# A change to a kernel

A Trainium2 kernel in Tile. Each change is traced through the code before it is run; then its result is given, and at the end why.

## The inputs

From the reference program:

~~~python
D_MODEL = 1024
BATCH = 1
SEQ = 512
DEPTH = 2
DA_HEADS = 4
DA_QK_DIM = 64
DA_V_DIM = 2 * DA_QK_DIM
DA_QK_WIDTH = DA_HEADS * 2 * DA_QK_DIM
DA_WIDTH = DA_HEADS * DA_V_DIM
ROPE_THETA = 500000.0
ROT_DIM = DA_QK_DIM // 4
Q_BLOCK = 128
HG_HEADS = 4
HG_K_DIM = 128
HG_V_DIM = 128
HG_K_WIDTH = HG_HEADS * HG_K_DIM
HG_V_WIDTH = HG_HEADS * HG_V_DIM
HG_CHUNK = 64
FFN_HIDDEN = -(-8 * D_MODEL // (3 * 256)) * 256
NORM_EPS = 1e-6
IN_SIZES = (DA_QK_WIDTH, DA_QK_WIDTH, DA_WIDTH,
            HG_K_WIDTH, HG_K_WIDTH, HG_K_WIDTH, HG_V_WIDTH, HG_V_WIDTH,
            D_MODEL, D_MODEL)
IN_WIDTH = sum(IN_SIZES)
kernel_name = "hybrid_diffattn_hgrn2_gated_encoder"
_drawn_inputs = setup_inputs
def setup_inputs(seed: int = 0) -> dict:
    key = jax.random.key(seed)
    ks = jax.random.split(key, 18)
    nrm = jax.random.normal
    f32 = jnp.float32
    x = nrm(ks[0], (BATCH, SEQ, D_MODEL), f32)
    offset = jax.random.randint(ks[1], (BATCH, 1), 0, 1024, dtype=jnp.int32)
    positions = offset + jnp.arange(SEQ, dtype=jnp.int32)[None, :]
    w_in = nrm(ks[2], (DEPTH, D_MODEL, IN_WIDTH), f32) * D_MODEL ** -0.5
    da_lambda = nrm(ks[3], (DEPTH, 4, DA_QK_DIM), f32) * 0.1
    da_norm = 1.0 + 0.02 * nrm(ks[4], (DEPTH, DA_WIDTH), f32)
    hg_lb_logits = 0.5 * nrm(ks[5], (2, DEPTH, HG_K_WIDTH), f32)
    hg_norm = 1.0 + 0.02 * nrm(ks[6], (DEPTH, HG_V_WIDTH), f32)
    w_a = nrm(ks[7], (DEPTH, DA_WIDTH, D_MODEL), f32) * DA_WIDTH ** -0.5
    w_b = nrm(ks[8], (DEPTH, HG_V_WIDTH, D_MODEL), f32) * HG_V_WIDTH ** -0.5
    w_o = nrm(ks[9], (DEPTH, D_MODEL, D_MODEL), f32) * D_MODEL ** -0.5
    attn_norm = 1.0 + 0.02 * nrm(ks[10], (DEPTH, D_MODEL), f32)
    ffn_norm = 1.0 + 0.02 * nrm(ks[11], (DEPTH, D_MODEL), f32)
    w_gate = nrm(ks[12], (DEPTH, D_MODEL, FFN_HIDDEN), f32) * D_MODEL ** -0.5
    w_up = nrm(ks[13], (DEPTH, D_MODEL, FFN_HIDDEN), f32) * D_MODEL ** -0.5
    w_down = nrm(ks[14], (DEPTH, FFN_HIDDEN, D_MODEL), f32) * FFN_HIDDEN ** -0.5
    final_norm = 1.0 + 0.02 * nrm(ks[15], (D_MODEL,), f32)
    return {"x": x, "positions": positions, "w_in": w_in, "da_lambda": da_lambda,
            "da_norm": da_norm, "hg_lb_logits": hg_lb_logits, "hg_norm": hg_norm,
            "w_a": w_a, "w_b": w_b, "w_o": w_o, "attn_norm": attn_norm,
            "ffn_norm": ffn_norm, "w_gate": w_gate, "w_up": w_up, "w_down": w_down,
            "final_norm": final_norm}
def setup_inputs(seed=0):
    import zlib
    import numpy as np
    out = dict(_drawn_inputs(seed))
    spreads = {}
    factors = {'da_norm': 4.741, 'hg_norm': 6.614, 'ffn_norm': 2.972, 'final_norm': 2.865}
    for name, (base, spread) in spreads.items():
        noise = np.random.default_rng([zlib.crc32(name.encode()), seed]).standard_normal(out[name].shape)
        drawn = base * np.exp(spread * noise) if base else spread * noise
        out[name] = __import__('jax').numpy.asarray(drawn.astype(out[name].dtype))
    for name, factor in factors.items():
        out[name] = (out[name] * factor).astype(out[name].dtype)
    return out
~~~

## The kernel

This version passes the check below.

~~~python
import math
from contextlib import ExitStack
import concourse.bass as bass
import concourse.tile as tile
from concourse import mybir
from concourse.masks import make_identity
from concourse._compat import with_exitstack
F32 = mybir.dt.float32
F32R = mybir.dt.float32r
I32 = mybir.dt.int32
I8 = mybir.dt.int8
AF = mybir.ActivationFunctionType
ALU = mybir.AluOpType
AX = mybir.AxisListType
PSUM = bass.MemoryType.PSUM
P = 128
D = 1024
DC = D // P
T = 512
TC = T // P
LAYERS = 2
HEADS = 4
FFN = 2816
FC = FFN // P
EPS = 1e-6
THETA = 500000.0
ROT = 16
FAC = 4
A_Q, A_K, A_V, B_Q, B_FF, B_FB, B_I, B_G, G_A, G_B = (
    0, 512, 1024, 1536, 2048, 2560, 3072, 3584, 4096, 5120)
V_ATT, V_FFN, V_DA, V_HG, V_LB = 0, 16, 32, 40, 48
def _bits(x, n):
    m, e = math.frexp(x)
    return math.ldexp(math.floor(m * (1 << n)), e - n)
@with_exitstack
def kernel_body(
    ctx: ExitStack,
    tc: tile.TileContext,
    x: bass.AP,
    small: bass.AP,
    positions: bass.AP,
    w_in: bass.AP,
    da_lambda: bass.AP,
    w_a: bass.AP,
    w_b: bass.AP,
    w_o: bass.AP,
    w_gate: bass.AP,
    w_up: bass.AP,
    w_down: bass.AP,
    final_norm: bass.AP,
    out: bass.AP,
):
    nc = tc.nc
    PE, DVE, ACT, POOL = nc.tensor, nc.vector, nc.scalar, nc.gpsimd
    load = nc.sync.dma_start
    urgent = tc.high_priority
    def act(o, i, func, bias=None, scale=None, accum=None):
        kw = {}
        if bias is not None:
            kw["bias"] = bias
        if scale is not None:
            kw["scale"] = scale
        if accum is not None:
            kw["accum_out"] = accum
        return ACT.activation(o, i, func, **kw)
    def tt(o, a, b, op):
        return DVE.tensor_tensor(o, a, b, op)
    def stt(o, a, s, b, op0, op1):
        return DVE.scalar_tensor_tensor(o, a, s, b, op0, op1)
    def tsc(o, a, s1, s2, op0, op1=None):
        if op1 is None:
            return DVE.tensor_scalar(o, a, s1, None, op0)
        return DVE.tensor_scalar(o, a, s1, s2, op0, op1)
    def split_act(src, hi, lo):
        return ACT.copy(hi, src), tt(lo, src, hi.bitcast(F32), ALU.subtract)
    def behind(ins, other):
        tc.add_manual_dep(ins.ins, other.ins.name,
                          mybir.DependencyInfo(mybir.DependencyClass.NoSync, mybir.DependencyReason.DATA),
                          reason="keep the tensor engine from waiting")
    cp = ctx.enter_context(tc.tile_pool(name="const", bufs=1))
    wp = ctx.enter_context(tc.tile_pool(name="wraw", bufs=2))
    hp = ctx.enter_context(tc.tile_pool(name="wsplit", bufs=3))
    pm = ctx.enter_context(tc.tile_pool(name="pmain", bufs=4, space=PSUM))
    pside = ctx.enter_context(tc.tile_pool(name="pside", bufs=4, space=PSUM))
    sm = ctx.enter_context(tc.tile_pool(name="small", bufs=2))
    def bank(name="s"):
        return pside.tile([P, T], F32, tag="s", name=name)
    def mbank(name="m"):
        return pm.tile([P, T], F32, tag="m", name=name)
    ident = cp.tile([P, P], F32, name="ident")
    make_identity(nc, ident)
    ones = cp.tile([P, P], F32, name="ones")
    DVE.memset(ones, 1.0)
    ones_r = cp.tile([P, P], F32R, name="ones_r")
    DVE.tensor_copy(ones_r, ones)
    eps = cp.tile([P, 1], F32, name="eps")
    DVE.memset(eps, EPS)
    one = cp.tile([P, 1], F32, name="one")
    DVE.memset(one, 1.0)
    seg = cp.tile([P, 8 * 65], F32, name="seg")
    DVE.memset(seg, 1.0)
    DVE.memset(seg.rearrange("p (b c) -> p b c", c=65)[:, :, 0:1], 0.0)
    masks = cp.tile([P, 5, P], I8, name="masks")
    vecs = cp.tile([P, 64], F32, name="vecs")
    cos = cp.tile([P, TC, 8], F32, name="cos")
    sin = cp.tile([P, TC, 8], F32, name="sin")
    dcoef = cp.tile([P, LAYERS, 2], F32, name="dcoef")
    lbt = cp.tile([P, 8], F32, name="lbt")
    ln1m = cp.tile([P, 8], F32, name="ln1m")
    dgain = cp.tile([P, 8], F32, name="dgain")
    xT = cp.tile([P, DC, T], F32, name="xT")
    hh = cp.tile([P, DC, T], F32R, tag="hh", name="hh")
    hl = cp.tile([P, DC, T], F32R, tag="hl", name="hl")
    rbc = cp.tile([P, T], F32, name="rbc")
    rcol = cp.tile([P, TC], F32, name="rcol")
    rcol8 = cp.tile([P, TC], F32, name="rcol8")
    sacc = cp.tile([P, T], F32, name="sacc")
    ready = {}
    def normed(src, c, gain):
        hi = act(hh[:, c, :], src, AF.Copy, scale=gain)
        return hi, stt(hl[:, c, :], src, gain, hh[:, c, :].bitcast(F32), ALU.mult, ALU.subtract)
    def squares(c, first):
        if first:
            act(sacc, xT[:, c, :], AF.Square)
        else:
            sq = sm.tile([P, T], F32, tag="sq", name="sq")
            act(sq, xT[:, c, :], AF.Square)
            tt(sacc, sacc, sq, ALU.add)
    def absorb(c, gain, first):
        normed(xT[:, c, :], c, gain)
        squares(c, first)
    def rsqrt_mean(o, ps, n):
        act(o, ps, AF.Ln, bias=eps, scale=1.0 / n)
        return act(o, o, AF.Exp, scale=-0.5)
    def row_scale(cols):
        sh = sm.tile([P, T], F32R, tag="sqh", name="sqh", bufs=1)
        sl = sm.tile([P, T], F32R, tag="sql", name="sql", bufs=1)
        _, mark = split_act(sacc, sh, sl)
        ps = bank("ssx")
        behind(PE.matmul(ps, ones_r, sh, start=True, stop=False), mark)
        PE.matmul(ps, ones_r, sl, start=False, stop=True)
        done = rsqrt_mean(rbc, ps, D)
        if cols:
            pt = bank("rt")
            for i in range(TC):
                PE.transpose(pt[:, i * P:(i + 1) * P], rbc[:, i * P:(i + 1) * P], ident)
            DVE.tensor_copy(rcol, pt.rearrange("p (i c) -> p i c", c=P)[:, :, 0])
            tsc(rcol8, rcol, 0.125, None, ALU.mult)
        return done
    def wload(src):
        _, k, c = src.shape
        raw = wp.tile([P, 2048], F32, tag="raw", name="raw")
        v = raw[:, :k * c].rearrange("p (k c) -> p k c", c=c)
        load(v, src)
        return v
    def wsplit(v):
        _, k, c = v.shape
        hi = hp.tile([P, 1024], F32R, tag="hi", name="hi")[:, :k * c].rearrange("p (k c) -> p k c", c=c)
        lo = hp.tile([P, 1024], F32R, tag="lo", name="lo")[:, :k * c].rearrange("p (k c) -> p k c", c=c)
        split_act(v, hi, lo)
        return hi, lo
    def rows(w, k0, nk, c0, n):
        return w[k0 * P:(k0 + nk) * P, c0:c0 + n].rearrange("(k p) c -> p k c", p=P)
    def mm3(ps, lh, ll, rh, rl, start, stop):
        PE.matmul(ps, lh, rh, start=start, stop=False)
        PE.matmul(ps, lh, rl, start=False, stop=False)
        PE.matmul(ps, ll, rh, start=False, stop=stop)
    def project_fm(w, cols, evac, k=DC, ah=None, al=None):
        ah = hh if ah is None else ah
        al = hl if al is None else al
        width = 2048 // k
        i = 0
        while i < len(cols):
            n = 1
            parts = ready.pop(cols[i], None)
            if parts is None:
                while n * P < width and i + n < len(cols) and cols[i + n] == cols[i] + n * P:
                    n += 1
                with urgent():
                    raw = wload(rows(w, 0, k, cols[i], n * P))
            for j in range(n):
                with urgent():
                    wh, wl = parts or wsplit(raw[:, :, j * P:(j + 1) * P])
                ps = mbank()
                for c in range(k):
                    mm3(ps, wh[:, c, :], wl[:, c, :], ah[:, c, :], al[:, c, :], c == 0, c == k - 1)
                with urgent():
                    evac(i + j, ps)
            i += n
    def project_tm(w, c0, evac):
        ps = [mbank() for _ in range(TC)]
        for g in range(2):
            with urgent():
                raw = wload(rows(w, 4 * g, 4, c0, 512))
            for s in range(2):
                with urgent():
                    wh, wl = wsplit(raw[:, 2 * s:2 * s + 2, :])
                for t in range(TC):
                    for j in range(2):
                        c = 4 * g + 2 * s + j
                        tok = slice(t * P, (t + 1) * P)
                        mm3(ps[t], hh[:, c, tok], hl[:, c, tok], wh[:, j, :], wl[:, j, :],
                            c == 0, c == DC - 1)
        for t in range(TC):
            with urgent():
                evac(t, ps[t])
    lnexp = ACT.preload_act_table_set("natural_log_exp_and_others")
    for j in range(5):
        b = 1 << j
        m = masks[:, j, :]
        POOL.memset(m, 1)
        POOL.affine_select(out=m, in_=m, pattern=[[-b, P // b], [0, b]], base=0, channel_multiplier=1,
                           compare_op=ALU.is_ge, fill=0)
        POOL.affine_select(out=m, in_=m, pattern=[[b, P // b], [0, b]], base=b - 1, channel_multiplier=-1,
                           compare_op=ALU.is_ge, fill=0)
    with tc.tile_pool(name="init", bufs=1, reuse_waits="tile") as ip:
        posi = ip.tile([P, TC], I32, name="posi")
        lam = ip.tile([P, 512], F32, name="lam")
        chunks = lambda c, n: load(xT[:, c:c + n, :], x[c * P:(c + n) * P, :].rearrange("(c p) t -> p c t", p=P))
        scale = lambda c, n: norms.extend(normed(xT[:, i, :], i, vecs[:, V_ATT + i:V_ATT + i + 1])
                                          for i in range(c, c + n))
        norms = []
        with urgent():
            ACT.dma_start(vecs, small)
            first = [wp.tile([P, 2048], F32, tag="raw", name="raw")[:, :DC * P].rearrange("p (k c) -> p k c", c=P)
                     for _ in range(2)]
            chunks(0, 1)
            load(first[0][:, 0:4, :], rows(w_in[0], 0, 4, B_FF + 0 * P, P))
            load(first[0][:, 4:8, :], rows(w_in[0], 4, 4, B_FF + 0 * P, P))
            chunks(1, 2)
            chunks(3, 2)
            load(first[1][:, 0:8, :], rows(w_in[0], 0, 8, B_FF + 1 * P, P))
            chunks(5, 3)
            load(posi, positions.rearrange("o (c p) -> p (o c)", p=P))
        load(lam, da_lambda.rearrange("l a b -> (l a b)").unsqueeze(0).to_broadcast([P, 512]))
        with urgent():
            for i in range(2):
                ready[B_FF + i * P] = [hp.tile([P, 1024], F32R, tag=tag, name=tag).rearrange("p (k c) -> p k c", c=P)
                                       for tag in ("hi", "lo")]
            def split(i, k0, n):
                hi, lo = ready[B_FF + i * P]
                k = slice(k0, k0 + n)
                norms.append(split_act(first[i][:, k, :], hi[:, k, :], lo[:, k, :]))
            split(0, 0, 4)
            scale(0, 1)
            scale(1, 1)
            split(0, 4, 4)
            scale(2, 2)
            split(1, 0, 4)
            scale(4, 2)
            split(1, 4, 4)
            scale(6, 2)
            for a, b in zip(norms, norms[1:]):
                for j in range(2):
                    behind(b[j], a[j])
        with tc.issue_after(norms[-1][1].ins):
            for c in range(DC):
                squares(c, c == 0)
        with tc.issue_after(norms[-1][1].ins):
            lv = lam.rearrange("p (g j e) -> p g j e", j=2, e=64)
            lp = ip.tile([P, 4, 64], F32, name="lp")
            tt(lp, lv[:, :, 0, :], lv[:, :, 1, :], ALU.mult)
            ls = ip.tile([P, 4], F32, name="ls")
            DVE.tensor_reduce(ls, lp, AX.X, ALU.add)
            act(ls, ls, AF.Exp)
            for l in range(LAYERS):
                lam_init = 0.8 - 0.6 * math.exp(-0.3 * l)
                DVE.memset(dcoef[:, l, 0:1], 1.0)
                tt(dcoef[:, l, 1:2], ls[:, 2 * l + 1:2 * l + 2], ls[:, 2 * l:2 * l + 1], ALU.subtract)
                tsc(dcoef[:, l, 1:2], dcoef[:, l, 1:2], -lam_init, None, ALU.add)
                tsc(dgain[:, 4 * l:4 * l + 4], vecs[:, V_DA + 4 * l:V_DA + 4 * l + 4],
                    1.0 - lam_init, None, ALU.mult)
            lg = vecs[:, V_LB:V_LB + 16].rearrange("p (d l h) -> p d l h", d=2, l=2)
            sme = ip.tile([P, 2, 2, 4], F32, name="sme")
            smx = ip.tile([P, 2, 4], F32, name="smx")
            tt(smx, lg[:, :, 0, :], lg[:, :, 1, :], ALU.max)
            for l in range(2):
                tt(sme[:, :, l, :], lg[:, :, l, :], smx, ALU.subtract)
            sme_f = sme.rearrange("p d l h -> p (d l h)")
            act(sme_f, sme_f, AF.Exp)
            tt(smx, sme[:, :, 0, :], sme[:, :, 1, :], ALU.add)
            smx_f = smx.rearrange("p d h -> p (d h)")
            DVE.reciprocal(smx_f, smx_f)
            for l in range(2):
                tt(sme[:, :, l, :], sme[:, :, l, :], smx, ALU.mult)
            lbv = lbt.rearrange("p (d h) -> p d h", d=2)
            tt(lbv, sme[:, :, 0, :], sme[:, :, 1, :], ALU.add)
            tt(lbv, lbv, sme[:, :, 0, :], ALU.subtract)
            act(ln1m, lbt, AF.Ln, bias=one, scale=-1.0)
            scaled_in = row_scale(True)
            sins = []
            invf = ip.tile([P, 8], F32, name="invf")
            for i in range(8):
                DVE.memset(invf[:, i:i + 1], THETA ** (-2.0 * i / ROT))
            posf = ip.tile([P, TC], F32, name="posf")
            DVE.tensor_copy(posf, posi)
            ang = ip.tile([P, TC, 8], F32, name="ang")
            tt(ang, posf.unsqueeze(2).to_broadcast([P, TC, 8]),
               invf.unsqueeze(1).to_broadcast([P, TC, 8]), ALU.mult)
            ang = ang.rearrange("p a b -> p (a b)")
            magic = 1.5 * 2.0 ** 23
            tau = 2.0 * math.pi
            c1 = _bits(tau, 8)
            c2 = _bits(tau - c1, 8)
            c3 = _bits(tau - c1 - c2, 8)
            c4 = tau - c1 - c2 - c3
            lim = 3.1415925
            for dst, quarter in ((sin, 0.0), (cos, 0.25)):
                n = ip.tile([P, 32], F32, tag="n", name="n")
                nh = ip.tile([P, 32], F32, tag="nh", name="nh")
                r = ip.tile([P, 32], F32, tag="r", name="r")
                tsc(n, ang, 1.0 / tau, quarter, ALU.mult, ALU.add)
                tsc(n, n, magic, None, ALU.add)
                tsc(n, n, -magic, None, ALU.add)
                tsc(nh, n, 1.0 / 256, magic, ALU.mult, ALU.add)
                tsc(nh, nh, -magic, 256.0, ALU.add, ALU.mult)
                tt(n, n, nh, ALU.subtract)
                stt(r, nh, -c1, ang, ALU.mult, ALU.add)
                for part, c in ((n, c1), (nh, c2), (n, c2), (nh, c3), (n, c3), (nh, c4), (n, c4)):
                    stt(r, part, -c, r, ALU.mult, ALU.add)
                if quarter:
                    tsc(r, r, 0.5 * math.pi, None, ALU.add)
                tsc(r, r, lim, -lim, ALU.min, ALU.max)
                with tc.issue_after(scaled_in.ins):
                    sins.append(act(dst.rearrange("p a b -> p (a b)"), r, AF.Sin))
            with tc.issue_after(sins[-1].ins):
                lnexp = ACT.preload_act_table_set("natural_log_exp_and_others")
    def sigmoid(v):
        act(v, v, AF.Exp, scale=-1.0)
        act(v, v, AF.Ln, bias=one)
        return act(v, v, AF.Exp, scale=-1.0)
    def head_squares(ps):
        sq = sm.tile([P, T], F32, tag="sq", name="hsq")
        act(sq, ps, AF.Square)
        sh = sm.tile([P, T], F32R, tag="sqh", name="sqh", bufs=1)
        sl = sm.tile([P, T], F32R, tag="sql", name="sql", bufs=1)
        first = ACT.copy(sh, sq)
        tt(sl, sq, sh.bitcast(F32), ALU.subtract)
        return (ps, sq, sh, sl), first
    def head_norm(ps, sq, sh, sl, gain, mark):
        ss = bank("hss")
        mm = PE.matmul(ss, ones_r, sh, start=True, stop=False)
        if mark is not None:
            behind(mm, mark)
        PE.matmul(ss, ones_r, sl, start=False, stop=True)
        rsqrt_mean(sq, ss, P)
        stt(sq, ps, gain, sq, ALU.mult, ALU.mult)
        return sq
    def hgrn_head(l, h, q, z, sg, vB, oh, ol, hgp):
        flat = lambda v: v.rearrange("p d c -> p (d c)")
        blocks = lambda v: v.rearrange("p (b c) -> p b c", c=64)
        lk = hgp.tile([P, 2, T], F32, tag="lk", name="lk")
        cum = hgp.tile([P, 2, 8, 65], F32, tag="cum", name="cum")
        DVE.memset(cum[:, :, :, 0:1], 0.0)
        g16 = cum.rearrange("p d b c -> p (d b) c")[:, :, 1:65]
        lk16, z16 = blocks(flat(lk)), blocks(flat(z))
        act(lk, z, AF.Abs)
        act(lk, lk, AF.Exp, scale=-1.0)
        act(lk, lk, AF.Ln, bias=one)
        if l == 0:
            stt(g16, z16, 0.0, lk16, ALU.min, ALU.subtract)
            tt(lk16, g16, z16, ALU.subtract)
        else:
            stt(flat(lk), flat(z), 0.0, flat(lk), ALU.min, ALU.subtract)
            for d in range(2):
                col = slice(4 * d + h, 4 * d + h + 1)
                tsc(lk[:, d, :], lk[:, d, :], ln1m[:, col], None, ALU.add)
            act(g16, lk16, AF.Exp)
            for d in range(2):
                col = slice(4 * d + h, 4 * d + h + 1)
                act(cum[:, d, :, 1:65], cum[:, d, :, 1:65], AF.Ln, bias=lbt[:, col])
            tt(g16, g16, lk16, ALU.max)
            tt(lk, lk, z, ALU.subtract)
        kk = z
        act(kk, lk, AF.Exp)
        k0, k1 = kk[:, 0, :], kk[:, 1, :]
        tt(k0, k0, k1, ALU.add)
        ev = lambda v, i: v.rearrange("p b (c two) -> p b c two", two=2)[:, :, :, i]
        tt(ev(blocks(k1), 1), ev(blocks(lk[:, 0, :]), 0), ev(cum[:, 0, :, 1:65], 1), ALU.add)
        tt(ev(blocks(k1), 0), ev(blocks(lk[:, 1, :]), 1), ev(cum[:, 1, :, 1:65], 0), ALU.add)
        act(k1, k1, AF.Exp)
        tt(kk, kk, q.unsqueeze(1).to_broadcast([P, 2, T]), ALU.mult)
        for d in range(2):
            row = cum[:, d].rearrange("p b c -> p (b c)")
            DVE.tensor_tensor_scan(row, seg, row, 0.0, ALU.mult, ALU.add)
        cf, cb, xb = cum[:, 0, :, 1:65], cum[:, 1, :, 1:65], cum[:, 1, :, 0:64]
        af, ab = blocks(lk[:, 0, :]), blocks(lk[:, 1, :])
        tt(af, af, cf, ALU.subtract)
        tt(ab, ab, xb, ALU.add)
        tot = cum[:, :, :, 64]
        pre = sm.tile([P, 2, 4, 2], F32, tag="pre", name="pre")
        suf = sm.tile([P, 2, 4, 2], F32, tag="suf", name="suf")
        dec = sm.tile([P, 2, 4], F32, tag="dec", name="dec")
        t2 = tot.rearrange("p d (b two) -> p d b two", two=2)
        DVE.memset(pre[:, :, :, 0], 0.0)
        DVE.tensor_copy(pre[:, :, :, 1], t2[:, :, :, 0])
        DVE.tensor_copy(suf[:, :, :, 1], t2[:, :, :, 1])
        tt(suf[:, :, :, 0], t2[:, :, :, 0], t2[:, :, :, 1], ALU.add)
        act(dec, suf[:, :, :, 0], AF.Exp)
        def chunk_states(d):
            f = hgp.tile([P, 2, T], F32, tag="fac", name="fs", bufs=FAC)
            early, late = slice(0, 6), slice(2, 8)
            span = lambda v, r: v[:, d].rearrange("p b two -> p (b two)")[:, r].unsqueeze(2).to_broadcast([P, 6, 64])
            Q, K = blocks(f[:, 0, :]), blocks(f[:, 1, :])
            if d == 0:
                qr, kr = late, early
                tt(Q[:, qr], cf[:, qr], span(pre, qr), ALU.add)
                tt(K[:, kr], af[:, kr], span(suf, kr), ALU.add)
            else:
                qr, kr = early, late
                tt(Q[:, qr], span(suf, qr), xb[:, qr], ALU.subtract)
                tt(K[:, kr], ab[:, kr], span(pre, kr), ALU.add)
            act(Q[:, qr], Q[:, qr], AF.Exp)
            act(K[:, kr], K[:, kr], AF.Exp)
            qc, kc = slice(qr.start * 64, qr.stop * 64), kr.start // 2
            tt(f[:, 0, qc], f[:, 0, qc], q[:, qc], ALU.mult)
            return f, kc
        def turned(f, kc):
            pt = bank("kt")
            for i in range(3):
                c = (kc + i) * P
                PE.transpose(pt[:, i * P:(i + 1) * P], f[:, 1, c:c + P], ident)
            kt = hgp.tile([P, 3, P], F32, tag="kt", name="kt")
            return kt, ACT.copy(kt.rearrange("p i c -> p (i c)"), pt[:, :3 * P])
        def states(d, kt, kc, *marks):
            ps = bank("st")
            for i in range(3):
                mm = PE.matmul(ps[:, i * P:(i + 1) * P], kt[:, i, :], vB[:, kc + i, h * P:(h + 1) * P],
                               start=True, stop=True)
                for mark in marks:
                    behind(mm, mark)
            S = hgp.tile([P, 3, P], F32, tag=f"S{d}", name="S")
            order = (0, 1, 2) if d == 0 else (2, 1, 0)
            for n, i in enumerate(order):
                if n == 0:
                    DVE.tensor_copy(S[:, i, :], ps[:, i * P:(i + 1) * P])
                else:
                    stt(S[:, i, :], S[:, order[n - 1], :], dec[:, d, kc + i:kc + i + 1],
                        ps[:, i * P:(i + 1) * P], ALU.mult, ALU.add)
            return S
        def level(L):
            f = hgp.tile([P, 2, T], F32, tag="fac", name="fl", bufs=FAC)
            Q, K = blocks(f[:, 0, :]), blocks(f[:, 1, :])
            if L == 64:
                side = lambda v, i: v.rearrange("p (b two) c -> p b two c", two=2)[:, :, i]
                of, ob = [tot[:, d].rearrange("p (b two) -> p b two", two=2)[:, :, 0:1].to_broadcast([P, 4, 64])
                          for d in range(2)]
                act(side(Q, 1), side(cf, 1), AF.Exp)
                act(side(K, 1), side(ab, 1), AF.Exp)
                tt(side(Q, 0), ob, side(xb, 0), ALU.subtract)
                tt(side(K, 0), side(af, 0), of, ALU.add)
                act(side(Q, 0), side(Q, 0), AF.Exp)
                mark = act(side(K, 0), side(K, 0), AF.Exp)
            else:
                side = lambda v, i: v.rearrange("p b (n two c) -> p b n two c", two=2, c=L)[:, :, :, i]
                mid = lambda v: side(v, 0)[:, :, :, L - 1:L].to_broadcast([P, 8, 32 // L, L])
                of, ob = mid(cf), mid(cb)
                tt(side(Q, 1), side(cf, 1), of, ALU.subtract)
                tt(side(K, 1), side(ab, 1), ob, ALU.subtract)
                tt(side(Q, 0), ob, side(xb, 0), ALU.subtract)
                tt(side(K, 0), side(af, 0), of, ALU.add)
                mark = act(f, f, AF.Exp)
            tt(f[:, 0, :], f[:, 0, :], q, ALU.mult)
            return f[:, 1, :], f[:, 0, :], mark
        A = hgp.tile([P, TC, P], F32, tag="A", name="A")
        def scores(K, Q, mark):
            ps = bank("sc")
            for s in range(TC):
                c = slice(s * P, (s + 1) * P)
                mm = PE.matmul(ps[:, c], K[:, c], Q[:, c], start=True, stop=True)
                behind(mm, mark)
            return ps.rearrange("p (i c) -> p i c", c=P), mm
        def place(L, pv):
            if L == 64:
                ACT.copy(A, pv)
            elif L >= 16:
                for i in range(64 // L):
                    c = slice(i * 2 * L, (i + 1) * 2 * L)
                    ACT.copy(A[c, :, c], pv[c, :, c])
            else:
                j = (2 * L).bit_length() - 1 if L else 0
                DVE.copy_predicated(A, masks[:, j, :].unsqueeze(1).to_broadcast([P, TC, P]), pv)
        ff, fk = chunk_states(0)
        fb, bk = chunk_states(1)
        kf, _ = turned(ff, fk)
        kb, turn = turned(fb, bk)
        done = None
        for L in (64, 32, 16, 8, 4, 2):
            *kq, mark = level(L)
            if L == 32:
                S = [states(0, kf, fk, turn, mark), states(1, kb, bk, turn, mark)]
            if done is not None:
                place(done[0], scores(*done[1], mark)[0])
            done = (L, kq)
        kh = hgp.tile([P, 2, T], F32R, tag="fac", name="kh", bufs=FAC)
        kl = hgp.tile([P, 2, T], F32R, tag="fac", name="kl", bufs=FAC)
        mark = ACT.copy(kh, kk)
        tt(kl, kk, kh.bitcast(F32), ALU.subtract)
        pv, mark = scores(*done[1], mark)
        place(2, pv)
        for i in (1, 0):
            ps = bank("nr")
            behind(PE.matmul(ps, ones_r, kh[:, i, :], start=True, stop=False), mark)
            PE.matmul(ps, ones_r, kl[:, i, :], start=False, stop=True)
            place(i, ps.rearrange("p (i c) -> p i c", c=P))
        po = bank("po")
        last = None
        for c in range(TC):
            tok = slice(c * P, (c + 1) * P)
            terms = [(vB[:, c, h * P:(h + 1) * P], A[:, c, :])]
            if c < TC - 1:
                terms.insert(0, (S[1][:, c, :], fb[:, 0, tok]))
            if c > 0:
                terms.insert(0, (S[0][:, c - 1, :], ff[:, 0, tok]))
            for i, (a, b) in enumerate(terms):
                mm = PE.matmul(po[:, tok], a, b, start=i == 0, stop=i == len(terms) - 1)
                if last is not None:
                    behind(mm, last)
                last = mm
        g = V_HG + 4 * l + h
        parts, first = head_squares(po)
        with tc.issue_after(first.ins):
            mark = sigmoid(sg)
        o = head_norm(*parts, vecs[:, g:g + 1], mark)
        tt(o, o, sg, ALU.mult)
        split_act(o, oh, ol)
    def rope(v, tp):
        w = v.rearrange("p t (g e) -> p t g e", e=64)
        x1, x2 = w[:, :, :, 0:8], w[:, :, :, 8:16]
        cb = cos.unsqueeze(2).to_broadcast([P, TC, 8, 8])
        sb = sin.unsqueeze(2).to_broadcast([P, TC, 8, 8])
        tmp = tp.tile([P, 2, T], F32, tag="e", name="rp", bufs=2).rearrange("p a (b t g e) -> p (a b) t g e", b=2, t=TC, e=8)
        a, b, c, d = [tmp[:, i] for i in range(4)]
        tt(a, x1, cb, ALU.mult)
        tt(b, x2, sb, ALU.mult)
        tt(c, x2, cb, ALU.mult)
        tt(d, x1, sb, ALU.mult)
        tt(x1, a, b, ALU.subtract)
        tt(x2, c, d, ALU.add)
    def attention(l, aq, ak, avh, avl, oh, ol, ap):
        def operands(h):
            half = [slice(0, 64), slice(64, 128)]
            turned = []
            for src in (aq, ak):
                pt = bank("qkt")
                for t in range(TC):
                    PE.transpose(pt[:, t * P:(t + 1) * P], src[:, t, h * P:(h + 1) * P], ident)
                turned.append(pt)
            q2 = ap.tile([P, 2, T], F32R, tag="q2", name="q2", bufs=1)
            ka = ap.tile([P, 2, T], F32R, tag="ka", name="ka", bufs=1)
            kb = ap.tile([P, 2, T], F32R, tag="kb", name="kb", bufs=1)
            for pt, dst, swapped in ((turned[0], q2, None), (turned[1], ka, kb)):
                for c in range(2):
                    own, other = half[c], half[1 - c]
                    hi = dst[own, c, :]
                    ACT.copy(hi, pt[own, :])
                    mark = tt(dst[other, c, :], pt[own, :], hi.bitcast(F32), ALU.subtract)
                    if swapped is not None:
                        ACT.copy(swapped[other, c, :], pt[own, :])
                        mark = tt(swapped[own, c, :], pt[own, :], hi.bitcast(F32), ALU.subtract)
            return (q2, ka, kb), mark
        def exps(q2, ka, kb, t, mark):
            tok = slice(t * P, (t + 1) * P)
            nm = sm.tile([P, 2], F32, tag="nm", name="nm")
            den = sm.tile([P, 2], F32, tag="den", name="den")
            e = ap.tile([P, 2, T], F32, tag="e", name="e", bufs=2)
            ps = [bank("qk") for c in range(2)]
            for c in range(2):
                mm = PE.matmul(ps[c], q2[:, c, tok], ka[:, c, :], start=True, stop=False)
                if t == 0 and c == 0:
                    behind(mm, mark)
                PE.matmul(ps[c], q2[:, c, tok], kb[:, c, :], start=False, stop=True)
            for c in range(2):
                DVE.tensor_reduce(nm[:, c:c + 1], ps[c], AX.X, ALU.max, negate=True)
                mark = act(e[:, c, :], ps[c], AF.Exp, bias=nm[:, c:c + 1], accum=den[:, c:c + 1])
            return e, den, mark
        def weights(e, den):
            DVE.reciprocal(den, den)
            tt(den, den, dcoef[:, l, :], ALU.mult)
            tsc(e[:, 1, :], e[:, 1, :], den[:, 1:2], None, ALU.mult)
            return stt(e[:, 0, :], e[:, 0, :], den[:, 0:1], e[:, 1, :], ALU.mult, ALU.add)
        def values(h, wh, wl, mark):
            po = bank("ao")
            hc = slice(h * P, (h + 1) * P)
            for s in range(TC):
                if s == 0 and mark is not None:
                    behind(PE.matmul(po, avh[:, s, hc], wh[:, s, :], start=True, stop=False), mark)
                    PE.matmul(po, avh[:, s, hc], wl[:, s, :], start=False, stop=False)
                    PE.matmul(po, avl[:, s, hc], wh[:, s, :], start=False, stop=False)
                else:
                    mm3(po, avh[:, s, hc], avl[:, s, hc], wh[:, s, :], wl[:, s, :], s == 0, s == TC - 1)
            return head_squares(po)[0]
        def finish(h, parts, mark):
            o = head_norm(*parts, dgain[:, 4 * l + h:4 * l + h + 1], mark)
            split_act(o, oh[:, h, :], ol[:, h, :])
        todo = [(h, t) for h in range(HEADS) for t in range(TC)]
        ops, mark = operands(0)
        e, den, _ = exps(*ops, 0, mark)
        for n, (h, t) in enumerate(todo):
            mark = weights(e, den)
            if t == 0:
                if h:
                    parts = values(h - 1, wh, wl, mark)
                wh = ap.tile([P, TC, T], F32R, tag="wh", name="wh", bufs=1)
                wl = ap.tile([P, TC, T], F32R, tag="wl", name="wl", bufs=1)
            elif t == 1 and h:
                finish(h - 1, parts, mark)
            w, mark = e, None
            if n + 1 < len(todo):
                if t == TC - 1:
                    ops, mark = operands(h + 1)
                e, den, mark = exps(*ops, todo[n + 1][1], mark)
            pt = bank("wt")
            for s in range(TC):
                tr = PE.transpose(pt[:, s * P:(s + 1) * P], w[:, 0, s * P:(s + 1) * P], ident)
                if mark is not None:
                    behind(tr, mark)
            tok = slice(t * P, (t + 1) * P)
            split_act(pt.rearrange("p (s c) -> p s c", c=P), wh[:, :, tok], wl[:, :, tok])
        finish(HEADS - 1, values(HEADS - 1, wh, wl, None), None)
    last_silu = None
    for l in range(LAYERS):
        win = w_in[l]
        an = [vecs[:, V_FFN + 8 * l + c:V_FFN + 8 * l + c + 1] for c in range(DC)]
        with ExitStack() as mix:
            gp = mix.enter_context(tc.tile_pool(name=f"mix{l}", bufs=1, reuse_waits="tile"))
            obh = gp.tile([P, HEADS, T], F32R, tag="obh", name="obh")
            obl = gp.tile([P, HEADS, T], F32R, tag="obl", name="obl")
            aq = gp.tile([P, TC, 512], F32, name="aq")
            ak = gp.tile([P, TC, 512], F32, name="ak")
            gb = gp.tile([P, DC, T], F32, name="gb")
            def to_tm(dst, sc):
                return lambda t, ps: act(dst[:, t, :], ps, AF.Copy, scale=sc[:, t:t + 1])
            def scaled(dst):
                return lambda i, ps: tt(dst(i), ps, rbc, ALU.mult)
            def gate_b(i0, n):
                project_fm(win, [G_B + (i0 + i) * P for i in range(n)], scaled(lambda i: gb[:, i0 + i, :]))
                for i in range(i0, i0 + n, 1):
                    sigmoid(gb[:, i:min(i + 1, i0 + n), :])
            with tc.tile_pool(name=f"hgrn{l}", bufs=2, reuse_waits="tile") as hgp:
                vB = hgp.tile([P, TC, 512], F32, name="vB", bufs=1)
                heads = {}
                def gates_in(h0):
                    for h in (h0, h0 + 1):
                        heads[h] = (hgp.tile([P, T], F32, tag="q", name="q"),
                                    hgp.tile([P, 2, T], F32, tag="z", name="z"),
                                    hgp.tile([P, T], F32, tag="sg", name="sg"))
                    for d, c0 in ((0, B_FF), (1, B_FB)):
                        project_fm(win, [c0 + h0 * P, c0 + (h0 + 1) * P],
                                   scaled(lambda i: heads[h0 + i][1][:, d, :]))
                    project_fm(win, [B_Q + h0 * P, B_Q + (h0 + 1) * P], scaled(lambda i: heads[h0 + i][0]))
                def gates_out(h0):
                    project_fm(win, [B_G + h0 * P, B_G + (h0 + 1) * P], scaled(lambda i: heads[h0 + i][2]))
                def run(h):
                    hgrn_head(l, h, *heads[h], vB, obh[:, h, :], obl[:, h, :], hgp)
                gates_in(0)
                project_tm(win, B_I, to_tm(vB, rcol))
                gates_out(0)
                with tc.issue_after(lnexp.ins):
                    run(0)
                run(1)
                project_tm(win, A_Q, to_tm(aq, rcol8))
                gates_in(2)
                gates_out(2)
                run(2)
                run(3)
                project_tm(win, A_K, to_tm(ak, rcol))
                gate_b(0, 4)
            with tc.tile_pool(name=f"merge{l}", bufs=1, reuse_waits="tile") as gm, ExitStack() as late:
                oah = gm.tile([P, HEADS, T], F32R, name="oah")
                oal = gm.tile([P, HEADS, T], F32R, name="oal")
                avh = gm.tile([P, TC, 512], F32R, name="avh")
                avl = gm.tile([P, TC, 512], F32R, name="avl")
                def values(t, ps):
                    act(avh[:, t, :], ps, AF.Copy, scale=rcol[:, t:t + 1])
                    stt(avl[:, t, :], ps, rcol[:, t:t + 1], avh[:, t, :].bitcast(F32), ALU.mult, ALU.subtract)
                project_tm(win, A_V, values)
                with tc.tile_pool(name=f"attn{l}", bufs=1, reuse_waits="tile") as ap:
                    rope(aq, ap)
                    rope(ak, ap)
                    attention(l, aq, ak, avh, avl, oah, oal, ap)
                    gate_b(4, 4)
                    project_fm(w_b[l], [i * P for i in range(DC)],
                               lambda i, ps: tt(gb[:, i, :], gb[:, i, :], ps, ALU.mult),
                               k=4, ah=obh, al=obl)
                    ga = [gp.tile([P, HEADS, T], F32, tag=tag, name="ga") for tag in ("obh", "obl")]
                    for j in range(2):
                        project_fm(win, [G_A + (4 * j + i) * P for i in range(4)], scaled(lambda i: ga[j][:, i, :]))
                        for i in range(0, 4, 1):
                            sigmoid(ga[j][:, i:i + 1, :])
                mp = late.enter_context(tc.tile_pool(name=f"mrg{l}", bufs=1, reuse_waits="tile"))
                mh = mp.tile([P, DC, T], F32R, name="mh")
                ml = mp.tile([P, DC, T], F32R, name="ml")
                def merge(i, ps):
                    g = ga[i // 4][:, i % 4, :]
                    tt(g, g, ps, ALU.mult)
                    tt(gb[:, i, :], gb[:, i, :], g, ALU.add)
                    split_act(gb[:, i, :], mh[:, i, :], ml[:, i, :])
                project_fm(w_a[l], [i * P for i in range(DC)], merge, k=4, ah=oah, al=oal)
                def residual(i, ps):
                    tt(xT[:, i, :], xT[:, i, :], ps, ALU.add)
                    absorb(i, an[i], i == 0)
                project_fm(w_o[l], [i * P for i in range(DC)], residual, ah=mh, al=ml)
                row_scale(False)
        with tc.tile_pool(name=f"ffn{l}", bufs=2, reuse_waits="tile") as fp:
            gh = fp.tile([P, FC, T], F32R, name="gh", bufs=1)
            gl = fp.tile([P, FC, T], F32R, name="gl", bufs=1)
            for f0 in range(0, FC, 2):
                with urgent():
                    rg = wload(rows(w_gate[l], 0, DC, f0 * P, 256))
                    ru = wload(rows(w_up[l], 0, DC, f0 * P, 256))
                for f in (f0, f0 + 1):
                    c0 = slice((f - f0) * P, (f - f0 + 1) * P)
                    tmp = []
                    for raw in (rg, ru):
                        with urgent():
                            wh, wl = wsplit(raw[:, :, c0])
                        ps = mbank()
                        for c in range(DC):
                            mm3(ps, wh[:, c, :], wl[:, c, :], hh[:, c, :], hl[:, c, :], c == 0, c == DC - 1)
                        s = fp.tile([P, T], F32, tag=f"gu{len(tmp)}", name="gu")
                        with urgent():
                            tt(s, ps, rbc, ALU.mult)
                            if not tmp:
                                last_silu = act(s, s, AF.Silu)
                        tmp.append(s)
                    with urgent():
                        tt(tmp[0], tmp[0], tmp[1], ALU.mult)
                        split_act(tmp[0], gh[:, f, :], gl[:, f, :])
            with tc.issue_after(last_silu.ins):
                lnexp = ACT.preload_act_table_set("natural_log_exp_and_others")
            groups = [(0, 8), (8, 8), (16, 6)]
            if l < LAYERS - 1:
                nn = [vecs[:, V_ATT + 8 * (l + 1) + c:V_ATT + 8 * (l + 1) + c + 1] for c in range(DC)]
                for c0 in range(0, DC, 2):
                    ps = [mbank(), mbank()]
                    for k0, nk in groups:
                        with urgent():
                            raw = wload(rows(w_down[l], k0, nk, c0 * P, 256))
                        for j in range(2):
                            with urgent():
                                wh, wl = wsplit(raw[:, :, j * P:(j + 1) * P])
                            for k in range(nk):
                                f = k0 + k
                                mm3(ps[j], wh[:, k, :], wl[:, k, :], gh[:, f, :], gl[:, f, :],
                                    f == 0, f == FC - 1)
                    for j in range(2):
                        with urgent():
                            tt(xT[:, c0 + j, :], xT[:, c0 + j, :], ps[j], ALU.add)
                            absorb(c0 + j, nn[c0 + j], c0 + j == 0)
                with tc.issue_after(lnexp.ins):
                    row_scale(True)
            else:
                xt = cp.tile([P, TC, D], F32, tag="hh", name="xt")
                fng = cp.tile([P, D], F32, tag="hl", name="fng")
                load(fng, final_norm.unsqueeze(0).to_broadcast([P, D]))
                for t in range(TC):
                    for half in range(2):
                        pt = bank("xt")
                        for c in range(4):
                            PE.transpose(pt[:, c * P:(c + 1) * P],
                                         xT[:, 4 * half + c, t * P:(t + 1) * P], ident)
                        ACT.copy(xt[:, t, half * 512:(half + 1) * 512], pt)
                ps = [[mbank(), mbank()] if t < 2 else [bank(), bank()] for t in range(TC)]
                order = [(k, t, half) for k in range(FC - 3) for t in range(TC) for half in range(2)]
                order += [(k, t, half) for t in range(TC) for half in range(2) for k in range(FC - 3, FC)]
                sp = {}
                for k, t, half in order:
                    if k not in sp:
                        with urgent():
                            if k % 2 == 0:
                                raw = wload(rows(w_down[l], k, 2, 0, D))
                            sp[k] = wsplit(raw[:, k % 2:k % 2 + 1, :])
                    wh, wl = sp[k]
                    tok, cs = slice(t * P, (t + 1) * P), slice(half * 512, (half + 1) * 512)
                    mm3(ps[t][half], gh[:, k, tok], gl[:, k, tok], wh[:, 0, cs], wl[:, 0, cs],
                        k == 0, k == FC - 1)
                for t in range(TC):
                    ss = sm.tile([P, 2], F32, tag="fss", name="fss")
                    v = [xt[:, t, half * 512:(half + 1) * 512] for half in range(2)]
                    for half in range(2):
                        tt(v[half], v[half], ps[t][half], ALU.add)
                        sq = sm.tile([P, T], F32, tag="sq", name="sqf")
                        act(sq, v[half], AF.Square, accum=ss[:, half:half + 1])
                    tt(ss[:, 0:1], ss[:, 0:1], ss[:, 1:2], ALU.add)
                    for half in range(2):
                        tt(v[half], v[half], fng[:, half * 512:(half + 1) * 512], ALU.mult)
                    with tc.issue_after(lnexp.ins):
                        rsqrt_mean(ss[:, 0:1], ss[:, 0:1], D)
                    act(v[0], v[0], AF.Copy, scale=ss[:, 0:1])
                    tsc(v[1], v[1], ss[:, 0:1], None, ALU.mult)
                    for half in range(2):
                        load(out[0, t * P:(t + 1) * P, half * 512:(half + 1) * 512], v[half])
_INS = ['x', 'small', 'positions', 'w_in', 'da_lambda', 'w_a', 'w_b', 'w_o', 'w_gate', 'w_up', 'w_down', 'final_norm']
_OUTS = [((1, 512, 1024), 'float32')]
def _layout(inputs):
    import numpy as _np
    vectors = [_np.asarray(inputs[name]).reshape(-1, P) for name in (
        "attn_norm", "ffn_norm", "da_norm", "hg_norm", "hg_lb_logits")]
    return dict(inputs, x=_np.asarray(inputs["x"])[0].T, small=_np.concatenate(vectors).T)
def kernel(**inputs):
    import numpy as _np
    import concourse.bacc as _bacc
    import concourse.tile as _tile
    from concourse import mybir as _mybir
    from concourse.bass_utils import run_bass_kernel_spmd as _run
    nc = _bacc.Bacc("TRN2", target_bir_lowering=False, num_devices=1, dynamic_dma_scratch_size=1024)
    inputs = _layout(inputs)
    arrays, args = {}, []
    for name in _INS:
        a = _np.ascontiguousarray(inputs[name])
        arrays[f"in_{name}_dram"] = a
        args.append(nc.dram_tensor(f"in_{name}_dram", a.shape, _mybir.dt.from_np(a.dtype), kind="ExternalInput").ap())
    for i, (shape, dtype) in enumerate(_OUTS):
        dt = _mybir.dt.from_np(_np.dtype(dtype))
        args.append(nc.dram_tensor(f"out_{i}_dram", shape, dt, kind="ExternalOutput").ap())
    with _tile.TileContext(nc) as tc:
        kernel_body(tc, *args)
    r = _run(nc, [arrays], core_ids=[0])
    got = tuple(r.results[0][f"out_{i}_dram"] for i in range(len(_OUTS)))
    return got[0]
~~~

## The check

Each version is built for the chip and then run in the instruction-level simulator with its race detector on. The run must end, and the outputs must be finite and agree with the reference within bounds. A version can fail by a data race, a semaphore race, a deadlock, NaN or inf, wrong values, a read of memory that it has not written, or a refusal by the build. The simulator fills memory that was never written with NaN and refuses most reads of bytes that still belong to an earlier tile. Tile gives a tile its slot at its first write; tiles of one tag take their slots in the order in which the code first writes them, while other ready work may be reordered; a deadlock over slots is found when the kernel is built.

## Change 1, to the kernel above

~~~diff
--- before.py
+++ after.py
@@ -665,7 +665,7 @@
                 run(2)
                 run(3)
                 project_tm(win, A_K, to_tm(ak, rcol))
-                gate_b(0, 4)
+                gate_b(0, 3)
             with tc.tile_pool(name=f"merge{l}", bufs=1, reuse_waits="tile") as gm, ExitStack() as late:
                 oah = gm.tile([P, HEADS, T], F32R, name="oah")
                 oal = gm.tile([P, HEADS, T], F32R, name="oal")
@@ -679,7 +679,7 @@
                     rope(aq, ap)
                     rope(ak, ap)
                     attention(l, aq, ak, avh, avl, oah, oal, ap)
-                    gate_b(4, 4)
+                    gate_b(3, 4)
                     project_fm(w_b[l], [i * P for i in range(DC)],
                                lambda i, ps: tt(gb[:, i, :], gb[:, i, :], ps, ALU.mult),
                                k=4, ah=obh, al=obl)
~~~

### Trace

1. The diff, hunk by hunk.
   - Hunk 1: `gate_b(0, 4)` becomes `gate_b(0, 3)`, inside the pool `hgrn{l}`. It touches `gb[:, 0:3, :]`, the PSUM tag "m", and the weight tags "raw", "hi" and "lo".
   - Hunk 2: `gate_b(4, 4)` becomes `gate_b(3, 4)`, inside the pool `attn{l}`. It touches `gb[:, 3:7, :]` and the same tags.

2. Which chunks of `gb` are written? `gate_b(i0, n)` projects columns `G_B + (i0 + i) * P for i in range(n)` and evacuates with `scaled(lambda i: gb[:, i0 + i, :])`.
   - First call: i0=0, n=3, columns 5120, 5248, 5376, chunks 0, 1, 2.
   - Second call: i0=3, n=4, columns 5504, 5632, 5760, 5888, chunks 3, 4, 5, 6.
   - The union is 0..6. `gb` is `gp.tile([P, DC, T], F32, name="gb")` with DC=8, so chunk 7 (column 6016) is in neither call.

3. Does the sigmoid loop cover chunk 7? It runs `for i in range(i0, i0 + n, 1)` over `gb[:, i:min(i + 1, i0 + n), :]`. That gives i=0,1,2 and then i=3,4,5,6, with slices of one chunk each. No access reaches 7, so nothing here initialises it either.

4. Does `project_fm` widen a write? With k=8, width = 2048 // 8 = 256.
   - First call: i=0 loads n=2 columns; at i=2, `i + n < len(cols)` fails with 3 < 3, so n=1 and the load is 128 wide.
   - Second call: two loads of 256, from columns 5504 and 5760.
   - `wload` slices `raw[:, :k * c]` to 1024 elements for the odd load, and `wsplit(raw[:, :, 0:128])` gives [P, 8, 128], 1024 elements, which fits "hi" and "lo".
   - `evac(i + j, ps)` is called once per column, so the odd count is legal and writes no extra chunk.
   - `ready.pop` finds no G_B column, since its keys are B_FF and B_FF+128, both consumed in layer 0's `gates_in(0)`.

5. Who reads chunk 7? After `gate_b(3, 4)` the w_b projection runs `[i * P for i in range(DC)]` with `tt(gb[:, i, :], gb[:, i, :], ps, ALU.mult)`. At i=0, a middle i=3 and i=6 the operand holds the sigmoid. At i=7 the in-place multiply reads `gb[:, 7, :]` as its first input. Does any other line write it first in layer 0? The only mentions of `gb` are the allocation, `gate_b`, this multiply, and `merge`, which comes later. None does. The read at i=7 is of bytes this tile never wrote.

6. What would those bytes be? `gb` gets its slot in pool `mix0`, at its first write in `gate_b(0, 3)`. The pool has bufs=1 and `gb` has its own tag. The earlier pool `init` is closed before `mix0` opens, and its small tiles (`lam`, `posi`, `ang` and the rest, a few KiB per partition) may share the address range at the start of `mix0`. Chunk 7 starts 14336 bytes into `gb`, behind `obh`, `obl` (8 KiB each), `aq` and `ak` (8 KiB each) if laid out in order. That is far past the init tiles' extent: `lam` is 2048 bytes, `lp` 1024, and the others a few hundred. So in layer 0 the bytes were probably never written by anything and hold NaN, or else belong to an earlier tile. Either one is a read of memory with no valid data for this tile.

7. Could it surface first as NaN in an output? The fill is NaN, and `tt` at i=7 meets it as an operand at that instruction. The product would go to `merge` at i=7 through `tt(gb[:, i, :], gb[:, i, :], g, ALU.add)`, then to `mh[:, 7, :]`, and through w_o to every residual chunk. The output consequences lie downstream of the uninitialised read itself, so the read comes first.

8. Remaining places: race, slots and space. No tile is added or resized, so SBUF totals are unchanged. Semaphores are generated by Tile from the accesses. The "m" banks rotate through 4 buffers with each `ps` evacuated once by `scaled`. One projection fewer changes no order in which tiles of a tag are written and released, so no slot cycle appears. The builder could object to a read of a partly unwritten tile, but `gb` as a tile has a writer; the printed lines show no such refusal.

9. Weighing. The multiply at i=7 reads `gb[:, 7, :]` with no writer on any schedule. This is certain and is met in layer 0. The forecast is a failure by a read of never written memory, with NaN in the results as the less likely label for the same fault. Wrong finite values would need old finite bytes to be read without objection, which step 6 makes unlikely.

Verdict before the run: it reads memory that it has not written, or goes out of bounds (chance of passing: 2 in 100).

### Result

The version read memory that it had not written, or went out of bounds.

~~~text
RuntimeError: Attempt to read data for sbuf tensor gb_290 (id: 61) accessed memory that's uninitialized
~~~

## Trying a fix

Step 5 found this fault: `gb_290` in the message is the tile `gb`, read at i=7 by the w_b multiply although `gate_b(0, 3)` and `gate_b(3, 4)` write only chunks 0 to 6. The second call must supply chunk 7, keeping the first at three.

~~~diff
--- before.py
+++ after.py
@@ -680,5 +680,5 @@
                     rope(ak, ap)
                     attention(l, aq, ak, avh, avl, oah, oal, ap)
-                    gate_b(3, 4)
+                    gate_b(3, 5)
                     project_fm(w_b[l], [i * P for i in range(DC)],
                                lambda i, ps: tt(gb[:, i, :], gb[:, i, :], ps, ALU.mult),
~~~

`gate_b(3, 5)` projects columns 5504 to 6016 into chunks 3 to 7, so all eight chunks have a gate before the multiply. Its loads take 256, 256 and 128 columns, within "raw", and each split fits 1024 elements. No tile grows and the column total returns to eight per layer. The new risk is a different order on the "raw" and "m" slots, but each buffer is still released by its own split or evacuation, so a pass is likely. Chance of passing: 95 in 100.

The patched version passed the check.

The run confirms that adding chunk 7 to the second call is enough; the patched version was not run on a chip. The patch cures the fault: the first call keeps three chunks, and the five of the second complete `gb`. It gives up only the second call's count of four. That the w_b multiply is the refused read comes from the code's order, not from the message.

## Why change 1 failed

The rule comes from the check and the message: a VectorE multiply's read of never written bytes is refused, and writes to other chunks of the same tile do not excuse it. Before the change, `gate_b(0, 4)` and `gate_b(4, 4)` met at chunk 4 and together covered `DC`, which protected the multiply.

A chip would be harmed too (not run). By the code, the gate of the last 128 features is missing, and leftover SBUF bytes would be multiplied in.

The trace in hindsight. The forecast of the trace was right, by the real cause: steps 2 and 5 together decided it. Step 6 rested on a guess at address layout ("if laid out in order") and left open whether the bytes were never written or belonged to an earlier tile; the message calls them uninitialized, and the forecast did not need that layout. Step 7's answer, that the read comes before any NaN in an output, held: the read was refused. The patched version passed with chunk 7 covered, which bears the cause out.

To carry over. When a change alters how a range is split between calls that take a start and a count, add up the chunks each call writes and compare the union with the full range that the next reader walks.
